# A change to a kernel

A Trainium2 kernel in raw Bass. Each change is traced through the code before it is run; then its result is given, and at the end why.

## The inputs

From the reference program:

~~~python
D_MODEL = 1024
BATCH = 1
SEQ = 256
DEPTH = 2
PLE_DIM = 256
MIX_WIDTH = D_MODEL
RET_HEAD_DIM = 128
RET_HEADS = (MIX_WIDTH // 2) // RET_HEAD_DIM
RET_WIDTH = RET_HEADS * RET_HEAD_DIM
MOBA_HEAD_DIM = 128
MOBA_HEADS = (MIX_WIDTH - RET_WIDTH) // MOBA_HEAD_DIM
MOBA_WIDTH = MOBA_HEADS * MOBA_HEAD_DIM
SPLIT_SIZES = [RET_WIDTH] * 4 + [MOBA_WIDTH] * 4
IN_WIDTH = sum(SPLIT_SIZES)
RET_CHUNK = 128
MOBA_BLOCK = 256
MOBA_TOPK = 3
MOBA_Q_CHUNK = 64
N_BUCKETS = 32
MAX_DISTANCE = 2048
ROPE_THETA = 10000.0
EPS = 1e-6
NEG_INF = -1e30
N_EVEN = (DEPTH + 1) // 2
N_ODD = DEPTH // 2
N_VRES = max(N_EVEN - 1, 0)
MIX_HALF = D_MODEL // 2
RW_WIDTH = MIX_HALF
RW_HEAD_DIM = 64
RW_HEADS = RW_WIDTH // RW_HEAD_DIM
RW_DECAY_RANK = 64
RW_ICLR_RANK = 64
RW_GATE_RANK = 128
RW_VRES_RANK = 32
RW_SHIFT_COLS = 3 * RW_WIDTH + RW_DECAY_RANK + RW_ICLR_RANK + RW_GATE_RANK
RW_LN_EPS = 64e-5
POOL_WIDTH = MIX_HALF
POOL_WINDOWS = (2, 4, 8, 16)
POOL_GROUPS = len(POOL_WINDOWS)
def setup_inputs(seed=0):
    out = dict(first_inputs(seed))
    for name, value in second_inputs(seed + 1).items():
        if name != "x":
            out[name + "_2"] = value
    return out
def setup_inputs(seed=0):
    import zlib
    import numpy as np
    out = dict(_drawn_inputs(seed))
    spreads = {}
    factors = {'ret_norm_g': 3.928,
     'q_norm_g': 8.0,
     'k_norm_g': 8.0,
     'ple_norm_g': 3.144,
     'norm_mix_g_2': 4.44,
     'norm_ffn_g_2': 4.589,
     'rw_w2_2': 5.876,
     'rw_a0_2': 5.714,
     'rw_k_k_2': 53.288,
     'rw_k_a_2': 4.792,
     'rw_ln_g_2': 59.417,
     'rw_ln_b_2': 8.0,
     'pool_scale_2': 7.602,
     'da_q_norm_2': 44.338,
     'da_k_norm_2': 21.554,
     'da_lam_q1_2': 3.786,
     'da_lam_k1_2': 4.448,
     'da_lam_q2_2': 4.761,
     'da_lam_k2_2': 3.936,
     'da_subln_2': 64.0,
     's5_a_re_2': 64.0,
     's5_a_im_2': 64.0,
     's5_log_step_2': 64.0,
     's5_b_re_2': 64.0,
     's5_b_im_2': 64.0,
     's5_c_re_2': 64.0,
     's5_c_im_2': 64.0,
     'moe_b_group_2': 8.0,
     'moe_b_expert_2': 8.0}
    for name, (base, spread) in spreads.items():
        noise = np.random.default_rng([zlib.crc32(name.encode()), seed]).standard_normal(out[name].shape)
        drawn = base * np.exp(spread * noise) if base else spread * noise
        out[name] = jnp.asarray(drawn.astype(out[name].dtype))
    for name, factor in factors.items():
        out[name] = (out[name] * factor).astype(out[name].dtype)
    return out
~~~

## The kernel

This version passes the check below. Parts that the changes do not touch are left out, as marked.

~~~python
from contextlib import ExitStack
import numpy as np
import concourse.bass as bass
from concourse import mybir
P = 128
S = 256
TT = S // P
D = 1024
KT = D // P
HALF = 512
HT = HALF // P
DEPTH = 2
# ... lines 13 to 22 left out
SP_ = 64
SC = 16
NPAIR = SG // 2
NE = 32
NG = 4
CAP = 32
HID = 512
SLOTS = 6
# ... lines 31 to 47 left out
AX = mybir.AxisListType
# ... lines 49 to 60 left out
    c["slots"] = np.tile(np.arange(CAP) + 1, (P, 2))
# ... lines 62 to 66 left out
    half = 64
# ... lines 68 to 112 left out
    where, at = {}, 0
    for k, v in consts.items():
        where[k] = (at, v.shape[1])
# ... lines 116 to 131 left out
    def __init__(self, nc, name):
        self.sem, self.n = nc.alloc_semaphore(name), 0
    def mark(self, ins):
        self.n += 1
        ins.then_inc(self.sem, 1)
    def wait(self, eng):
        eng.wait_ge(self.sem, self.n)
    def link(self, eng, ins):
        self.mark(ins)
        self.wait(eng)
class Program:
    def __init__(self, nc, A, out, wheres, ctx):
        self.nc, self.A, self.out, self.ctx = nc, A, out, ctx
# ... lines 145 to 148 left out
        self.xs = sb("x_normed", [P, TT, D])
# ... lines 150 to 156 left out
        self.small = sb("small", [P, 512])
        self.banks = ctx.enter_context(nc.psum_tensor("banks", [P, 8 * 512], F32))
        self.ps = [self.banks[:, b * 512:(b + 1) * 512] for b in range(8)]
        self.landed = [nc.alloc_semaphore(f"weights_landed_{s}") for s in range(SLOTS)]
# ... lines 161 to 163 left out
        self.dve_steps = Steps(nc, "dve_steps")
        self.pool_steps = Steps(nc, "pool_steps")
        self.chunks = []
        self.turned_from = 0
        self.sent = 0
        self.limit = 0
        self.turns = sb("moe_turns", [P, 1], I32)
        self.moe_landed = [[[nc.alloc_semaphore(f"moe{ly}_{pair}_landed_{j}") for j in range(SLOTS)]
# ... lines 172 to 174 left out
        self.s5_bc_landed = nc.alloc_semaphore("s5_b_c_landed")
# ... lines 176 to 179 left out
        self.out_written = nc.alloc_semaphore("out_written")
    def sb(self, name, shape, dt=F32):
        return self.ctx.enter_context(self.nc.sbuf_tensor(name, shape, dt))
    def sem(self, name):
        self.phase_sems.append(self.nc.alloc_semaphore(name))
        return self.phase_sems[-1]
    def end_phase(self, keep=()):
        self.nc.clear_and_free_semaphores(self.phase_sems)
        self.nc.all_engine_barrier()
        self.phase_sems, self.free_when = list(keep), {}
    def con(self, k):
        at, n = self.where_res[k]
        return self.res[:, at:at + n]
    def take(self, n):
        at = self.at
# ... lines 195 to 197 left out
    def send(self, sp, upto):
        while self.sent < min(upto, self.limit):
            i = self.sent
            src, k, n = self.chunks[i]
            if i - SLOTS in self.free_when:
                sp.wait_ge(*self.free_when[i - SLOTS])
            at = self.slot(i)
            sp.dma_start(self.ring[:, at, 0:k * n], src).then_inc(self.landed[at], 16)
            self.sent += 1
# ... lines 207 to 209 left out
        at = self.slot(i)
        pe.wait_ge(self.landed[at], 16 * sum(self.slot(j) == at for j in range(i + 1)))
        _, k, n = self.chunks[i]
# ... lines 213 to 219 left out
    sm = g.small
    ident = g.con("ident")
    def act(eng):
        for tt in range(TT):
# ... lines 224 to 233 left out
        for tt in range(TT):
# ... lines 235 to 261 left out
        ins = pe.matmul(bank, lhsT[:, k, tt * P:(tt + 1) * P], w[:, k, n], start=(k == 0), stop=(k == k_all - 1))
    return ins
class Counted:
    def __init__(self, sem, base):
        self.sem, self.base = sem, base
# ... lines 267 to 269 left out
    def __init__(self, g, sems, k, at, gain, banks):
        self.g, self.gain, self.banks = g, gain, banks
        sm = g.small
        self.part, self.eps_, self.root_, self.rstd = (sm[:, at + o:at + o + n] for o, n in ((0, 4), (4, 2), (6, 2), (8, 2)))
        self.s_sq, self.s_eps, self.s_rt, self.s_xs, self.s_tr, self.s_hT = \
            (Counted(sem, k * n) for sem, n in zip(sems, (4, 2, 2, 2, 4, 4)))
# ... lines 276 to 278 left out
        half = slice(ch * HALF, (ch + 1) * HALF)
# ... lines 280 to 318 left out
class FirstSems:
    PER_LAYER = (("prj", "projected", 16), ("ev", "evacuated", 12), ("rot", "rotated", 4), ("mean", "qk_mean", 2),
# ... lines 321 to 329 left out
        at = [FirstSems() for _ in range(DEPTH)]
        sems = {k: g.sem("first_" + name) for k, name, _ in FirstSems.PER_LAYER}
# ... lines 332 to 336 left out
def first_layers(g):
    nc, A, ps = g.nc, g.A, g.ps
    ident = g.con("ident")
    n_first = sum(n for _, n in g.where_first.values())
    consts = g.arena[:, g.arena_size - n_first:]
    con = {k: consts[:, at:at + n] for k, (at, n) in g.where_first.items()}
    g.at = 0
    bias = g.take(RH * 3 * P)
    table = g.take(4)
    gcol = [g.take(KT) for _ in range(DEPTH)]
# ... lines 347 to 364 left out
    sm = g.small
# ... lines 366 to 374 left out
    s_x = [g.sem(f"x_landed_{tt}") for tt in range(TT)]
# ... lines 376 to 392 left out
    UNITS = ((4, 0), (5, 0), (4, 1), (5, 1), (0, 0), (0, 1), (1, 0), (1, 1), (2, 0), (2, 1), (6, 0), (6, 1),
# ... lines 394 to 398 left out
    part = lambda j: (slice(None), j // 2, slice((j % 2) * HALF, (j % 2 + 1) * HALF))
# ... lines 400 to 588 left out
            def gated(q, j):
                dve.wait_ge(*q.en(j // 2 + 1))
                dve.wait_ge(*q.gs(j + 1))
                link(dve, TT_(e[part(j)], e[part(j)], sig[j % 2], ALU.mult))
                TT_(g.x[part(j)], g.x[part(j)], e[part(j)], ALU.add).then_inc(q.gu.sem, 1)
# ... lines 594 to 836 left out
def even_layer(g, c0):
    nc, A, ps = g.nc, g.A, g.ps
    g.at = 0
    ident = g.con("ident")
    cols = g.take(64)
    gcol, mu, w0, a0 = cols[:, 0:8], cols[:, 8:22], cols[:, 22:26], cols[:, 26:30]
# ... lines 843 to 851 left out
    con = {k: ec[:, at:at + n] for k, (at, n) in g.where_even.items()}
# ... lines 853 to 869 left out
    sm = g.small
# ... lines 871 to 879 left out
    T, Z = blocks(hT_flat[:, 0:1024]), blocks(hT_flat[:, 1024:2048])
    AkV = flat(a).rearrange("p (a n) -> p a n", a=TT)
    X = flat(L)[:, 0:512]
# ... lines 883 to 886 left out
    half = lambda ap, q: ap[:, q].rearrange("p a i t -> p (a i) t")
# ... lines 888 to 905 left out
    s_S, s_X, s_Xc, s_dS, s_rS, s_y = (g.sem("rwkv_" + n) for n in ("state", "X", "X_added", "dS", "r_state", "y"))
    s_ye, s_yr, s_var, s_std = (g.sem("rwkv_" + n) for n in ("y_copied", "y_read", "var", "std"))
    s_mix, s_mt, s_mT, s_w, s_add = (g.sem("even_" + n) for n in ("mixed", "mix_transposed", "mixT", "out_y", "out_x"))
    for c, n in enumerate((1, 3, 5, 7, 9)):
# ... lines 910 to 915 stand in the diff
    byp = lambda ap: ap.rearrange("p (i q e) -> p i q e", q=2, e=64)
    with nc.Block() as block:
        @block.sync
        def _(sp):
            sp.dma_start(gcol, A["even_norm_g"]).then_inc(s_gain, 16)
            for dst, name in ((mu, "rw_mu"), (w0, "rw_w0"), (a0, "rw_a0"), (k_k, "rw_k_k"),
                              (k_a, "rw_k_a"), (r_k, "rw_r_k"), (pscale, "pool_scale"), (ec, "c_even")):
                sp.dma_start(dst, A[name]).then_inc(s_par, 16)
            sp.dma_start(lora[0:64, :], A["rw_w2"][0]).then_inc(s_par, 16)
            sp.dma_start(lora[64:P, :], A["rw_a2"][0]).then_inc(s_par, 16)
# ... lines 926 to 933 left out
                sp.dma_start(dst, A["moe_weights"][0, pair, j]).then_inc(sem[j], 16)
# ... lines 935 to 938 left out
            sp.dma_start(moe_params(g), A["moe_par"][0]).then_inc(g.moe_par_landed[0], 16)
# ... lines 940 to 946 left out
# ... lines 947 to 952 stand in the diff
# ... lines 953 to 1048 left out
            router.squares(act, 1, 1)
# ... lines 1050 to 1055 stand in the diff
            TT_ = dve.tensor_tensor
# ... lines 1057 to 1190 left out
            for c in range(4):
# ... lines 1192 to 1205 left out
                    TT_(St[(c + 1) % 2], Ssum, dec(c), ALU.mult).then_inc(s_S, 1)
# ... lines 1207 to 1213 stand in the diff
                dve.wait_ge(s_w, j + 1)
                TT_(w, w, ps[j], ALU.add).then_inc(s_add, 1)
# ... lines 1216 to 1223 left out
            router.logits_out(dve, 0)
# ... lines 1225 to 1231 stand in the diff
                bank = ps[UNIT_BANK[u]]
# ... lines 1233 to 1441 left out
            router.logits(pe, 0)
# ... lines 1443 to 1450 stand in the diff
PI_B = float(np.float32(TWO_PI - PI_A))
SIN_SCALE = 6.283184
LAM_INIT = 0.8 - 0.6 * float(np.exp(-0.3))
class S5:
    def __init__(self, g, name):
        g.at = 0
        con = {k: g.take(n) for k, (at, n) in g.where_odd.items()}
        self.con = con
        self.qkg, self.subln, self.lams = g.take(P), g.take(P), g.take(256)
        self.gcol, self.dcol = g.take(KT), g.take(HT)
        self.a_re, self.a_im, self.step = (g.take(NPAIR) for _ in range(3))
        assert g.at == ODD_SMALL
        self.row_re, self.row_im, self.row_step = (g.take(HALF) for _ in range(3))
        g.at = EXTRA_AT
        self.B = g.take(SW).rearrange("p (d r a s) -> p d r a s", d=STEP, r=2, a=HT)
        of_c = lambda: g.take(2 * HALF).rearrange("p (r q c) -> p r q c", r=2, q=NPAIR)
        self.C = [of_c() for _ in range(STEP)]
        self.C_powers = g.arena[:, EXTRA_AT + SW:EXTRA_AT + 2 * SW].rearrange("p (d r q c) -> p d r q c", d=STEP, r=2, q=NPAIR)
        assert g.at == LAST_AT
        self.K = g.take(HALF).rearrange("p (a d c) -> p a d c", a=HT, d=STEP)
        names = ("t0", "th", "kk", "tmp", "turn", "sn", "cs", "rho", "rho_step", "lr", "li", "fr", "fi", "inv", "sq")
        self.col = {k: g.take(NPAIR) for k in names}
        g.at = SPLIT_AT
        self.C.append(of_c())
        self.bT = of_c()
        tile = lambda i: g.mix[:, 1024 * i:1024 * (i + 1)]
        self.cos, self.sin, self.rho, self.frac = (tile(i) for i in range(4))
        self.temps = g.hT[:, :, :].rearrange("p k t -> p (k t)")
        self.lam = g.small[:, 420:428]
        self.half_pi = g.small[:, 428:429]
# ... lines 1481 to 1487 left out
        link = g.dve_steps.link
# ... lines 1489 to 1522 left out
        link, mark = g.pool_steps.link, g.pool_steps.mark
        TT, TS = pool.tensor_tensor, pool.tensor_scalar
# ... lines 1525 to 1598 left out
def odd_layer(g, c0):
    nc, A, ps, v = g.nc, g.A, g.ps, g.s5
    ident = g.con("ident")
# ... lines 1602 to 1604 left out
    con, qkg, subln, lam = v.con, v.qkg, v.subln, v.lam
    sm = g.small
    g.at = ODD_SMALL
# ... lines 1608 to 1629 left out
    s_bu, s_bur, s_x, s_y = g.sem("s5_Bu"), g.sem("s5_Bu_read"), g.sem("s5_states"), g.sem("s5_y")
# ... lines 1631 to 1636 left out
    s_mt, s_mT, s_w, s_add = g.sem("odd_mix_transposed"), g.sem("odd_mixT"), g.sem("odd_out_y"), g.sem("odd_out_x")
    segs = (slice(0, P), slice(P, W3))
# ... lines 1639 to 1644 stand in the diff
    t4 = lambda ap: ap.rearrange("p (i c) -> p i c", i=4)
    states = lambda ap: ap.rearrange("p (q k) -> p q k", k=NK)
    x_re, x_im = quad[1], quad[0]
    with nc.Block() as block:
        @block.sync
        def _(sp):
            g.send(sp, c0 + 7)
            first, second = g.moe_landed[1][0:2]
            ring, extra = moe_ring(g, c0 + 7), g.extra
            def weights(pair, j, dst, sem):
                sp.dma_start(dst, A["moe_weights"][1, pair, j]).then_inc(sem[j], 16)
            sp.wait_ge(s_prj, 5)
            weights(0, 0, ring[0], first)
            sp.wait_ge(s_prj, 6)
            weights(0, 1, ring[1], first)
            sp.wait_ge(s_y, HT)
            weights(1, 1, extra[1][0], second)
            sp.wait_ge(s_prj, 8)
            weights(0, 2, ring[2], first)
            sp.wait_ge(s_gl, 2)
            weights(0, 3, ring[3], first)
            sp.wait_ge(s_sc, HT)
            weights(1, 0, extra[0][0], second)
            sp.wait_ge(s_on, TT)
            sp.dma_start(moe_params(g), A["moe_par"][1]).then_inc(g.moe_par_landed[1], 16)
            router.fourth(sp)
            sp.wait_ge(s_w, 3)
            weights(0, 4, ring[4], first)
# ... lines 1673 to 1678 stand in the diff
                bank = ps[UNIT_BANK[j]]
# ... lines 1680 to 1725 left out
            for tt in range(TT):
                act.wait_ge(s_mt, tt + 1)
                act.copy(g.mixT[:, 0:4, tt * P:(tt + 1) * P], ps[4 + tt].rearrange("p (k t) -> p k t", k=4)).then_inc(s_mT, 1)
# ... lines 1729 to 1735 left out
            router.squares(act, 1, 1)
# ... lines 1737 to 1742 stand in the diff
            TT_ = dve.tensor_tensor
# ... lines 1744 to 1778 left out
            for tt in range(TT):
# ... lines 1780 to 1790 left out
                dst, c_, s_ = halves(qk[:, tt, :]), halves(xc), halves(xsn)
# ... lines 1792 to 1810 left out
            for h in range(HT):
# ... lines 1812 to 1835 left out
                g.dve_steps.wait(dve)
# ... lines 1837 to 1843 left out
            link(dve, TT_(o8, o8, orstd.unsqueeze(2).to_broadcast([P, 2 * HT, P]), ALU.mult))
            dve.wait_ge(s_z, 2)
# ... lines 1846 to 1852 stand in the diff
                dve.wait_ge(s_w, j + 1)
                TT_(w, w, ps[j], ALU.add).then_inc(s_add, 1)
# ... lines 1855 to 1862 left out
            router.logits_out(dve, 0)
# ... lines 1864 to 1870 stand in the diff
                for r in range(2):
                    for i in range(4):
                        ins = pe.matmul(ps[4][32 * i:32 * i + 32, a * P:(a + 1) * P], v.bT[:, r, 4 * i + a, :],
                                        v.C_powers[:, :, r, 4 * i + a, :], start=(r == 0), stop=(r == 1),
                                        tile_position=(0, 32 * i))
# ... lines 1876 to 1909 left out
            for a in range(HT):
                for d in range(STEP):
                    for i in range(4):
                        w = slice(32 * i, 32 * i + 32)
                        pe.matmul(ps[a][w, d * NK:S], v.K[w, a, d, :],
                                  uT[w, a, 0:STEP - d, :].rearrange("p j k -> p (j k)"), start=(d == 0), stop=False,
                                  tile_position=(32 * i, 32 * i))
# ... lines 1917 to 2002 left out
# ... lines 2003 to 2010 stand in the diff
        self.g, self.ly = g, ly
        g.at = MOE_AT
        self.gcol = g.take(KT)
        sil_hid = g.take(2 * HID)
        self.sil, self.hid = sil_hid[:, 0:HID], sil_hid[:, HID:]
        at = g.at
        g.at = MOE_AT + KT
        self.wr = g.take(KT * 36).rearrange("p (k n) -> p k n", n=36)
        self.brow = g.take(36)
        self.wg = g.take(KT * 36).rearrange("p (k n) -> p k n", n=36)
        self.lg = g.take(TT * 36).rearrange("p (a n) -> p a n", a=TT)
        ge = lambda: g.take(TT * NE).rearrange("p (a n) -> p a n", a=TT)
        gr = lambda: g.take(TT * NG).rearrange("p (a n) -> p a n", a=TT)
        self.e1, self.oh1, self.oh2, self.sel = (ge() for _ in range(4))
        self.oh4, self.g4, self.v4 = (gr() for _ in range(3))
        assert g.at <= at
        g.at = at
        self.gate, self.rankm = ge(), ge()
        self.Pm = g.take(TT * 2 * CAP).rearrange("p (a e j) -> p a e j", a=TT, e=2)
        self.w1 = self.Pm.rearrange("p a e j -> p a (e j)")[:, :, 0:NE]
        self.Pg = g.take(TT * 4 * CAP).rearrange("p (a h e j) -> p a h e j", a=TT, h=2, e=2)
        self.PT = g.take(S)
# ... lines 2033 to 2050 stand in the diff
        for part in range(2):
            sp.dma_start(g.extra[3][part], g.A["moe_weights"][self.ly, 1, 3][:, part * 2048:(part + 1) * 2048])\
              .then_inc(g.moe_landed[self.ly][1][3], 16)
    def squares(self, act, tt, ch):
        half, j = slice(ch * HALF, (ch + 1) * HALF), 2 * tt + ch
        act.wait_ge(self.s_x, j + 1)
        act.activation(self.g.xs[:, tt, half], self.g.x[:, tt, half], ACT.Square,
                       accum_out=self.part[:, j:j + 1]).then_inc(self.s_sq, 1)
# ... lines 2059 to 2067 left out
    def exps(self, act):
        c2 = lambda at: self.g.small[:, at:at + 2]
        act.wait_ge(self.s_gd, 1)
# ... lines 2071 to 2079 stand in the diff
    def eps(self, dve, tt):
# ... lines 2081 to 2086 left out
    def scale_x(self, dve, tt):
        dve.tensor_scalar(self.g.xs[:, tt, :], self.g.x[:, tt, :], self.rstd[:, tt:tt + 1], None, ALU.mult).then_inc(self.s_xs, 1)
# ... lines 2089 to 2092 left out
    def select(self, dve):
        g, ps, sm = self.g, self.g.ps, self.g.small
        link = g.dve_steps.link
        c2 = lambda at: sm[:, at:at + 2]
        u2 = lambda ap, n: ap.unsqueeze(2).to_broadcast([P, TT, n])
        order = lambda n: g.con("order")[:, 0:n].unsqueeze(1).to_broadcast([P, TT, n])
        lg, e1, oh1, oh2, oh4, g4, w1, sel = self.lg, self.e1, self.oh1, self.oh2, self.oh4, self.g4, self.w1, self.sel
# ... lines 2100 to 2111 left out
        for tt in range(TT):
            g.dve_steps.mark(dve.tensor_tensor(e1v[:, tt], lge[:, tt], oh4[:, tt, :].unsqueeze(2).to_broadcast([P, NG, 8]), ALU.add))
        g.dve_steps.wait(dve)
        first_max(e1, c2(304), NE, oh1, w1)
        link(dve, dve.scalar_tensor_tensor(out=e1, in0=oh1, scalar=2 * NEG, in1=e1, op0=ALU.mult, op1=ALU.add))
        first_max(e1, c2(306), NE, oh2, w1)
# ... lines 2118 to 2123 stand in the diff
        link(dve, dve.tensor_scalar(c2(312), c2(320), 1.0, None, ALU.add))
# ... lines 2125 to 2139 stand in the diff
        link = self.g.dve_steps.link
        link(dve, dve.tensor_tensor(self.oh1, self.oh1, u2(c2(314)), ALU.mult))
        link(dve, dve.tensor_tensor(self.oh2, self.oh2, u2(c2(316)), ALU.mult))
        link(dve, dve.tensor_tensor(self.gate, self.oh1, self.oh2, ALU.add))
    def keep_clock(self, pe, n):
        ident = self.g.con("ident")
        for _ in range(n):
            pe.matmul(self.g.ps[7][:, 0:P], ident, ident, start=True, stop=True)
    def x_transposes(self, pe, tt, ch):
        pe.wait_ge(self.s_x, 2 * tt + ch + 1)
# ... lines 2150 to 2155 left out
    def logits(self, pe, tt):
        pe.wait_ge(self.s_wg, 1)
        for ch in range(2):
            pe.wait_ge(self.s_xT, 2 * tt + ch + 1)
            for kk in range(4):
                k = 4 * ch + kk
                ins = pe.matmul(self.g.ps[4 + tt][:, 0:36], self.xT[:, k, tt * P:(tt + 1) * P], self.wg[:, k, :],
                                start=(k == 0), stop=(k == KT - 1))
# ... lines 2164 to 2176 stand in the diff
        pe.matmul(ps[4][:, 64:64 + NE], before, sel[:, 0, :], start=True, stop=True)
        pe.matmul(ps[4][:, 64 + NE:64 + 2 * NE], ones, sel[:, 0, :], start=True, stop=False)
# ... lines 2179 to 2191 stand in the diff
    ring = moe_ring(g, c0)
    landed = g.moe_landed[ly]
    at_pair = ([[w] for w in ring], extra + [[ring[0]], [ring[1]]], [[ring[(j + 2) % SLOTS]] for j in range(SLOTS)])
    def up_w(where, j, e):
        parts = where[j]
        w = parts[e] if len(parts) == 2 else parts[0][:, e * 2048:(e + 1) * 2048]
        return w.rearrange("p (w k n) -> p w k n", w=2, k=2)
    def down_w(where, j):
        return where[j][0].rearrange("p (e f n) -> p e f n", e=2, f=2)
# ... lines 2201 to 2380 stand in the diff
    base = g.slot(c0 - 1) + 1
    return [g.ring[:, (base + j) % SLOTS, :] for j in range(SLOTS)]
def weight_plan(g):
    for i, (name, l, c0, c1, kt) in enumerate(ring_chunks()):
# ... lines 2385 to 2387 left out
def build(nc, A, out, wheres):
    with ExitStack() as ctx:
# ... lines 2390 to 2399 stand in the diff
    chunks = ring_chunks()
    r["ring_weights"] = np.zeros((len(chunks), P, SW), np.float32)
# ... lines 2402 to 2406 left out
    for quarter in range(4):
# ... lines 2408 to 2413 left out
    for half in range(2):
# ... lines 2415 to 2437 left out
    bT = np.zeros((2, SP_, 2, 4, HT, 2, SC), np.float32)
# ... lines 2439 to 2458 left out
        table, where = packed(consts)
# ... lines 2460 to 2462 left out
    A = {}
# ... lines 2464 to 2466 left out
        A[name] = nc.dram_tensor(f"in_{name}", a.shape, mybir.dt.from_np(a.dtype), kind="ExternalInput").ap()
# ... lines 2468 to 2471 left out
~~~

## The check

Each version is built for the chip and then run in the instruction-level simulator with its race detector on. The run must end, and the outputs must be finite and agree with the reference within bounds. A version can fail by a data race, a semaphore race, a deadlock, NaN or inf, wrong values, a read of memory that it has not written, or a refusal by the build. The simulator fills memory that was never written with NaN and refuses most reads of bytes that still belong to an earlier tile. The race detector takes semaphore waits and drains, with what follows from them, as order. Queue order serves between TensorE's matmuls and transposes, except in the row-tile case below; on another engine it does not order a compute instruction's write after an earlier compute instruction's read, whatever the distance. It also counts as data races, when nothing orders them, two engines on one PSUM bank and 32-partition quadrant, reads included; two matmuls from different row tiles of one tiling mode into one bank and quadrant; and two Pool instructions in which different Q7 cores both read or both write the same 16 partitions, the cores being counted from each operand's start partition. A wait on an engine's compute instruction covers its earlier compute instructions. Most reads of SBUF or PSUM bytes last written under another tensor's name are refused, padding included.

## Change 1, to the kernel above

~~~diff
--- before.py
+++ after.py
@@ -910,6 +910,7 @@
         g.free_when[c0 + c] = (s_prj, n)
     router = Router(g, 0)
     router.s_x = s_add
+    moe = Experts(g, 0, c0 + 7, router)
     UNIT_BANK = (4, 5, 6, 7, 4, 5, 6, 0, 1)
     TILE = (12, 4, 6, 0, 2, 8, 10)
     mu_, var, std, rstd = sm[:, 160:176], sm[:, 176:192], sm[:, 192:208], sm[:, 208:224]
@@ -947,6 +948,10 @@
             weights(1, 2, extra[2][0], second)
             sp.wait_ge(router.s_lg, TT)
             sp.dma_start(g.odd_par, A["odd_par"]).then_inc(g.odd_par_landed, 16)
+            moe.sync(sp)
+        @block.gpsimd
+        def _(pool):
+            moe.gpsimd(pool)
         @block.scalar
         def _(act):
             def copy_out(u):
@@ -1050,6 +1055,7 @@
             router.root(act, 1)
             router.copy_x(act, 1, 1)
             router.exps(act)
+            moe.scalar(act)
         @block.vector
         def _(dve):
             link, mark = g.dve_steps.link, g.dve_steps.mark
@@ -1207,7 +1213,6 @@
                 dve.wait_ge(s_S, c + 1)
             normed(0)
             normed(1)
-            router.prepare(dve)
             for j in range(4):
                 tt, ch = divmod(j, 2)
                 w = g.x[:, tt, ch * 512:(ch + 1) * 512]
@@ -1225,7 +1230,7 @@
             router.inverse(dve, 1)
             router.logits_out(dve, 1)
             router.select(dve)
-            router.gates(dve)
+            moe.vector(dve)
         @block.tensor
         def _(pe):
             def project(u):
@@ -1443,8 +1448,9 @@
             router.x_transposes(pe, 1, 1)
             router.logits(pe, 1)
             router.ranks(pe)
-    g.end_phase(router.sems)
-    return c0 + 7, router
+            moe.tensor(pe)
+    g.end_phase()
+    return c0 + 7
 MAGIC = 1.5 * 2 ** 23
 TWO_PI = 2 * np.pi
 PI_A = float(np.float32(6.28125))
@@ -1639,6 +1645,7 @@
     g.free_when[c0] = (s_prj, 2)
     router = Router(g, 1)
     router.s_x = s_add
+    moe = Experts(g, 1, c0 + 7, router)
     UNIT_BANK = (5, 6, 7, 4, 5, 6, 7, 5)
     GLU_BANK = (4, 6)
     bu = g.banks[:, 0:2048].rearrange("p (i r c) -> p i r c", i=4, r=2)
@@ -1673,6 +1680,7 @@
             sp.wait_ge(s_w, 4)
             weights(0, 5, ring[5], first)
             weights(1, 2, extra[2][0], second)
+            moe.sync(sp)
         @block.scalar
         def _(act):
             def copy_out(j):
@@ -1737,6 +1745,7 @@
             router.root(act, 1)
             router.copy_x(act, 1, 1)
             router.exps(act)
+            moe.scalar(act)
         @block.vector
         def _(dve):
             link, mark = g.dve_steps.link, g.dve_steps.mark
@@ -1846,7 +1855,6 @@
             for tt in range(TT):
                 TT_(g.mixn[:, tt, 0:HALF].rearrange("p (g e) -> p g e", e=P), o8[:, HT * tt:HT * tt + HT, :],
                     subln.unsqueeze(1).to_broadcast([P, HT, P]), ALU.mult).then_inc(s_on, 1)
-            router.prepare(dve)
             for j in range(4):
                 tt, ch = divmod(j, 2)
                 w = g.x[:, tt, ch * 512:(ch + 1) * 512]
@@ -1864,7 +1872,7 @@
             router.inverse(dve, 1)
             router.logits_out(dve, 1)
             router.select(dve)
-            router.gates(dve)
+            moe.vector(dve)
         @block.tensor
         def _(pe):
             for a in range(HT):
@@ -2003,8 +2011,9 @@
             router.x_transposes(pe, 1, 1)
             router.logits(pe, 1)
             router.ranks(pe)
-    g.end_phase(router.sems)
-    return c0 + 7, router
+            moe.tensor(pe)
+    g.end_phase()
+    return c0 + 7
 class Router:
     def __init__(self, g, ly):
         n_ = f"moe{ly}_"
@@ -2033,18 +2042,16 @@
         self.xg = g.take(KT * 2 * CAP).rearrange("p (k j) -> p k j", k=KT)
         self.hidT = g.take(4 * 2 * CAP).rearrange("p (f j) -> p f j", f=4)
         self.y = g.take(512)
-        self.zeros = self.y
-        self.closer = g.small[:, 400:401]
         assert g.at == MOE_AT + MOE_SIZE
         self.xT = g.arena[:, 0:KT * S].rearrange("p (k t) -> p k t", k=KT)
         sm = g.small
         self.part, self.eps_, self.root_, self.rstd = sm[:, 240:244], sm[:, 244:246], sm[:, 246:248], sm[:, 248:250]
         self.par_landed = g.moe_par_landed[ly]
         names = ("squares", "eps", "root", "xs", "x_transposed", "xT", "router_scaled", "logits", "logits_out", "exp_in", "exp",
-                 "selected", "ranks", "zeros", "P_ungated", "P", "sum_opened_and_P_transposed", "P_copied")
-        self.sems = [g.nc.alloc_semaphore(n_ + k) for k in names]
+                 "selected", "ranks", "turns", "P_ungated", "P", "P_transposed", "P_copied")
+        sems = [g.sem(n_ + k) for k in names]
         (self.s_sq, self.s_eps, self.s_rt, self.s_xs, self.s_tr, self.s_xT, self.s_wg, self.s_lg, self.s_lo, self.s_gd, self.s_ex,
-         self.s_sel, self.s_rk, self.s_zero, self.s_pm, self.s_P, self.s_Pt, self.s_PTc) = self.sems
+         self.s_sel, self.s_rk, self.s_turns, self.s_pm, self.s_P, self.s_Pt, self.s_PTc) = sems
         self.s_x = None
     def fourth(self, sp):
         g = self.g
@@ -2071,9 +2078,6 @@
         act.activation(self.v4, self.g4, ACT.Exp).then_inc(self.s_ex, 1)
         act.wait_ge(self.s_gd, 2)
         act.activation(c2(320), c2(318), ACT.Exp).then_inc(self.s_ex, 1)
-    def prepare(self, dve):
-        dve.memset(self.closer, 0.0).then_inc(self.s_zero, 1)
-        dve.memset(self.zeros, 0.0).then_inc(self.s_zero, 1)
     def scale_weights(self, dve):
         dve.wait_ge(self.par_landed, 16)
         dve.tensor_tensor(self.wg, self.wr, self.gcol.unsqueeze(2).to_broadcast([P, KT, 36]), ALU.mult).then_inc(self.s_wg, 1)
@@ -2118,6 +2122,13 @@
         dve.tensor_tensor(sel, oh1, oh2, ALU.add).then_inc(self.s_sel, 1)
         dve.tensor_tensor(c2(318), c2(306), c2(304), ALU.subtract).then_inc(self.s_gd, 1)
         self.scale_x(dve, 1)
+        dve.wait_ge(self.s_sel, 1)
+        dve.wait_ge(self.s_rk, 1)
+        pr = ps[4][:, 64:64 + TT * NE].rearrange("p (a n) -> p a n", a=TT)
+        link(dve, dve.scalar_tensor_tensor(out=self.rankm, in0=pr, scalar=1.0, in1=sel, op0=ALU.add, op1=ALU.mult))
+    def shares(self, dve):
+        link = self.g.dve_steps.link
+        c2 = lambda at: self.g.small[:, at:at + 2]
         dve.wait_ge(self.s_ex, 2)
         link(dve, dve.tensor_reduce(c2(308), self.v4, AX.X, ALU.add))
         link(dve, dve.reciprocal(c2(310), c2(308)))
@@ -2125,15 +2136,13 @@
         link(dve, dve.reciprocal(c2(314), c2(312)))
         link(dve, dve.tensor_tensor(c2(314), c2(314), c2(310), ALU.mult))
         link(dve, dve.tensor_tensor(c2(316), c2(314), c2(320), ALU.mult))
-        dve.wait_ge(self.s_sel, 1)
-        dve.wait_ge(self.s_rk, 1)
-        pr = ps[4][:, 64:64 + TT * NE].rearrange("p (a n) -> p a n", a=TT)
-        link(dve, dve.scalar_tensor_tensor(out=self.rankm, in0=pr, scalar=1.0, in1=sel, op0=ALU.add, op1=ALU.mult))
-        link(dve, dve.tensor_reduce(sm[:, 330:331], ps[4][:, 128:128 + NE], AX.X, ALU.max))
+    def count_turns(self, dve):
+        g, sm, link = self.g, self.g.small, self.g.dve_steps.link
         more = S // CAP - 1
+        link(dve, dve.tensor_reduce(sm[:, 330:331], g.ps[4][:, 128:128 + NE], AX.X, ALU.max))
         link(dve, dve.tensor_tensor(sm[:, 332:332 + more], sm[:, 330:331].to_broadcast([P, more]), g.con("full"), ALU.is_gt))
         link(dve, dve.tensor_reduce(sm[:, 340:341], sm[:, 332:332 + more], AX.X, ALU.add))
-        link(dve, dve.tensor_scalar(g.turns[:, :], sm[:, 340:341], 1.0, None, ALU.add))
+        dve.tensor_scalar(g.turns[:, :], sm[:, 340:341], 1.0, None, ALU.add).then_inc(self.s_turns, 1)
     def gates(self, dve):
         c2 = lambda at: self.g.small[:, at:at + 2]
         u2 = lambda ap: ap.unsqueeze(2).to_broadcast([P, TT, NE])
@@ -2164,13 +2173,8 @@
         ins.then_inc(self.s_lg, 1)
     def ranks(self, pe):
         g, ps, sel = self.g, self.g.ps, self.sel
-        pe.wait_ge(self.s_zero, 2)
-        pe.wait_ge(self.s_x, 4)
-        for b in range(4):
-            ins = pe.matmul(ps[b][:, :], self.zeros[:, 0:P], self.zeros, start=True, stop=False)
-        ins.then_inc(self.s_Pt, 1)
         pe.wait_ge(self.s_xT, 4)
-        self.keep_clock(pe, 6)
+        self.keep_clock(pe, 20)
         pe.wait_ge(self.s_lo, TT)
         pe.wait_ge(self.s_sel, 1)
         before, ones = g.con("before"), g.con("ones")
@@ -2179,13 +2183,16 @@
         pe.matmul(ps[4][:, 64 + NE:64 + 2 * NE], before, sel[:, 1, :], start=False, stop=True)
         pe.matmul(ps[4][:, 128:128 + NE], ones, sel[:, 0, :], start=True, stop=False)
         pe.matmul(ps[4][:, 128:128 + NE], ones, sel[:, 1, :], start=False, stop=True).then_inc(self.s_rk, 1)
-        self.keep_clock(pe, 10)
-def moe_layer(g, ly, c0, router):
+        self.keep_clock(pe, 5)
+class Experts:
+    def __init__(self, g, ly, c0, router):
+        self.sync, self.scalar, self.vector, self.tensor, self.gpsimd = expert_functions(g, ly, c0, router)
+def expert_functions(g, ly, c0, router):
     nc, A, ps = g.nc, g.A, g.ps
     n_ = f"moe{ly}_"
     ident = g.con("ident")
     gcol, sil, hid, gate, rankm = router.gcol, router.sil, router.hid, router.gate, router.rankm
-    Pm, Pg, PT, xg, hidT, y, closer = router.Pm, router.Pg, router.PT, router.xg, router.hidT, router.y, router.closer
+    Pm, Pg, PT, xg, hidT, y = router.Pm, router.Pg, router.PT, router.xg, router.hidT, router.y
     s_pm, s_P, s_Pt, s_PTc = router.s_pm, router.s_P, router.s_Pt, router.s_PTc
     extra = g.extra
     NP = NE // 2
@@ -2201,180 +2208,189 @@
     s_G, s_xg, s_gu = g.sem(n_ + "gathered"), g.sem(n_ + "x_copied"), g.sem(n_ + "gate_up_quarters")
     s_sl, s_h, s_ht, s_hc = (g.sem(n_ + k) for k in ("silu", "hidden", "hidden_transposed", "hidden_copied"))
     s_da, s_dn, s_yc = (g.sem(n_ + k) for k in ("down_half", "down", "y_copied"))
-    s_sub, s_fin, s_add = g.sem(n_ + "ranks_lowered"), g.sem(n_ + "sum_closed"), g.sem(n_ + "added")
-    turns = lambda eng: eng.value_load(g.turns[0:1, 0:1], min_val=1, max_val=S // CAP)
+    s_sub, s_add = g.sem(n_ + "ranks_lowered"), g.sem(n_ + "added")
+    s_sum = [g.sem(n_ + f"summed_{b}") for b in range(4)]
+    def turns(eng):
+        eng.wait_ge(router.s_turns, 1)
+        return eng.value_load(g.turns[0:1, 0:1], min_val=1, max_val=S // CAP)
     b_gu, b_dn, b_x, b_t = ps[4], ps[5], ps[6], ps[7]
     if ly == 0:
         g.s5 = S5(g, n_)
         s5_of_pool, s5_exps, s5_constants, s5_tables, s5_of_vector = s5_parameters(g, s_gu)
-    with nc.Block() as block:
+    def gpsimd(pool):
+        s5_of_pool(pool)
+    def sync(sp):
+        def released(j, n, more):
+            sp.wait_ge(*((s_gu, n * 4 + (more * 4 + j - 3)) if j < 4 else ((s_da, s_dn)[j - 4], n + more)))
+        def load(group, pair, j):
+            for part, dst in enumerate(at_pair[group][j]):
+                n = dst.shape[1]
+                sp.dma_start(dst, A["moe_weights"][ly, pair, j][:, part * n:(part + 1) * n]).then_inc(landed[group][j], 16)
+        for j in range(4, 6):
+            released(j - 4, 0, 1)
+            load(1, 1, j)
+        for j in range(SLOTS):
+            released((2, 3, 4, 5, 4, 5)[j], 0, 1 if j < 4 else 2)
+            load(2, 2, j)
         if ly == 0:
-            @block.gpsimd
-            def _(pool):
-                s5_of_pool(pool)
-        @block.sync
-        def _(sp):
-            T = turns(sp)
-            def released(j, n, more):
-                sp.wait_ge(*((s_gu, n * 4 + (more * 4 + j - 3)) if j < 4 else ((s_da, s_dn)[j - 4], n + more)))
-            def load(group, pair, j):
-                for part, dst in enumerate(at_pair[group][j]):
-                    n = dst.shape[1]
-                    sp.dma_start(dst, A["moe_weights"][ly, pair, j][:, part * n:(part + 1) * n]).then_inc(landed[group][j], 16)
-            for j in range(4, 6):
-                released(j - 4, 0, 1)
-                load(1, 1, j)
+            for dst, name in ((g.s5.B[:, 0], "s5_b"), (g.s5.C[0], "s5_c"), (g.s5.bT, "s5_bT")):
+                sp.dma_start(dst, A[name]).then_inc(g.s5_bc_landed, 16)
+        T = turns(sp)
+        with sp.Fori(0, T) as t:
+            with sp.Fori(0, NP - 3) as i:
+                for j in range(SLOTS):
+                    released(j, t * NP + i, 3)
+                    load(2, i + 3, j)
+            with sp.If(t < T - 1):
+                for pair in range(3):
+                    for j in range(SLOTS):
+                        released(j, t * NP, pair + NP)
+                        load(2, pair, j)
+        g.limit = len(g.chunks)
+        if c0 < g.limit:
             for j in range(SLOTS):
-                released((2, 3, 4, 5, 4, 5)[j], 0, 1 if j < 4 else 2)
-                load(2, 2, j)
-            if ly == 0:
-                for dst, name in ((g.s5.B[:, 0], "s5_b"), (g.s5.C[0], "s5_c"), (g.s5.bT, "s5_bT")):
-                    sp.dma_start(dst, A[name]).then_inc(g.s5_bc_landed, 16)
-            with sp.Fori(0, T) as t:
-                with sp.Fori(0, NP - 3) as i:
-                    for j in range(SLOTS):
-                        released(j, t * NP + i, 3)
-                        load(2, i + 3, j)
-                with sp.If(t < T - 1):
-                    for pair in range(3):
-                        for j in range(SLOTS):
-                            released(j, t * NP, pair + NP)
-                            load(2, pair, j)
-            g.limit = len(g.chunks)
-            if c0 < g.limit:
-                for j in range(SLOTS):
-                    sp.wait_ge(*((s_gu, T * NP * 4) if j < 4 else ((s_da, s_dn)[j - 4], T * NP)))
-                    g.send(sp, c0 + j + 1)
-            else:
-                for j in range(4):
-                    at = (slice(None), j // 2, slice((j % 2) * 512, (j % 2 + 1) * 512))
-                    sp.wait_ge(s_add, j + 1)
-                    sp.dma_start(g.out[0].rearrange("(a p) n -> p a n", p=P)[at], g.x[at]).then_inc(g.out_written, 16)
-                sp.wait_ge(g.out_written, 64)
-        @block.scalar
-        def _(act):
-            def of_pair(n):
-                act.wait_ge(s_gu, n * 4 + 4)
-                act.activation(sil[0:2 * CAP, :], b_gu[0:2 * CAP, :], ACT.Silu).then_inc(s_sl, 1)
-                act.wait_ge(s_ht, n + 1)
-                act.copy(hidT, b_t[:, 0:8 * CAP].rearrange("p (f j) -> p f j", f=4)).then_inc(s_hc, 1)
-                act.wait_ge(s_Pt, n + 2)
-                act.copy(PT, b_t[:, S:2 * S]).then_inc(s_PTc, 1)
-                act.wait_ge(s_dn, n + 1)
-                act.copy(y, b_dn[:, :]).then_inc(s_yc, 1)
-            own = 0
-            if ly == 0:
-                own = 6
-                s5_exps(act)
-                for n in range(own):
-                    of_pair(n)
-                    if n == 3:
-                        s5_constants(act)
-                    if n == 4:
-                        s5_tables(act)
-            T = turns(act)
-            with act.Fori(0, T * NP - own) as i:
-                of_pair(i + own)
-        @block.vector
-        def _(dve):
-            slots = g.con("slots").rearrange("p (e j) -> p e j", e=2).unsqueeze(1).to_broadcast([P, TT, 2, CAP])
-            of_pair = lambda ap, i: ap[:, :, bass.ds(i * 2, 2)].unsqueeze(3).to_broadcast([P, TT, 2, CAP])
-            def pick(i):
-                dve.tensor_tensor(Pm, slots, of_pair(rankm, i), ALU.is_equal).then_inc(s_pm, 1)
-            def before_hidden(i, n):
-                dve.wait_ge(s_G, n + 1)
-                dve.tensor_tensor(xg, b_x[:, :].rearrange("p (k j) -> p k j", k=KT),
-                                  gcol.unsqueeze(2).to_broadcast([P, KT, 2 * CAP]), ALU.mult).then_inc(s_xg, 1)
-                dve.wait_ge(s_pm, n + 1)
-                dve.wait_ge(s_Pt, n + 1)
-                for h in range(2):
-                    dve.tensor_tensor(Pg[:, :, h], Pm, of_pair(gate, i), ALU.mult).then_inc(s_P, 1)
-                dve.wait_ge(s_P, n * 2 + 2)
-            def hidden(n):
-                dve.wait_ge(s_sl, n + 1)
-                dve.tensor_tensor(hid[0:2 * CAP, :], sil[0:2 * CAP, :], b_gu[2 * CAP:4 * CAP, :], ALU.mult).then_inc(s_h, 1)
-            pick(0)
-            if ly == 0:
-                s5_of_vector(dve)
-            with dve.Fori(0, turns(dve)) as t:
-                with dve.Fori(0, NP - 1) as i:
-                    before_hidden(i, t * NP + i)
-                    pick(i + 1)
-                    hidden(t * NP + i)
-                before_hidden(NP - 1, t * NP + (NP - 1))
-                dve.tensor_scalar(rankm, rankm, float(-CAP), None, ALU.add).then_inc(s_sub, 1)
-                dve.wait_ge(s_sub, t + 1)
-                pick(0)
-                hidden(t * NP + (NP - 1))
+                sp.wait_ge(*((s_gu, T * NP * 4) if j < 4 else ((s_da, s_dn)[j - 4], T * NP)))
+                g.send(sp, c0 + j + 1)
+        else:
             for j in range(4):
-                v = g.x[:, j // 2, (j % 2) * 512:(j % 2 + 1) * 512]
-                dve.wait_ge(s_fin, j + 1)
-                dve.tensor_tensor(v, v, ps[j][:, :], ALU.add).then_inc(s_add, 1)
-            dve.wait_ge(s_add, 4)
-        @block.tensor
-        def _(pe):
-            def gather(n):
-                pe.wait_ge(s_pm, n + 1)
-                for k in range(KT):
-                    for tt in range(TT):
-                        ins = pe.matmul(b_x[:, k * 2 * CAP:(k + 1) * 2 * CAP], g.xs[:, tt, k * P:(k + 1) * P],
-                                        Pm[:, tt].rearrange("p e j -> p (e j)"), start=(tt == 0), stop=(tt == TT - 1))
-                ins.then_inc(s_G, 1)
-            def gate_up(quarter, group, m):
-                where = at_pair[group]
-                pe.wait_ge(landed[group][quarter], 16 * len(where[quarter]) * (m + 1))
-                for k in range(2):
-                    for which in range(2):
-                        for e in range(2):
-                            q = (2 * which + e) * CAP
-                            ins = pe.matmul(b_gu[q:q + CAP, :], xg[:, 2 * quarter + k, e * CAP:(e + 1) * CAP],
-                                            up_w(where, quarter, e)[:, which, k, :], start=(quarter == 0 and k == 0),
-                                            stop=(quarter == 3 and k == 1), tile_position=(0, q))
-                ins.then_inc(s_gu, 1)
-            def down(half, group, m):
-                pe.wait_ge(landed[group][4 + half], 16 * (m + 1))
-                for f in range(2):
-                    for nh in range(2):
-                        for e in range(2):
-                            q = (2 * nh + e) * CAP
-                            ins = pe.matmul(b_dn[q:q + CAP, :], hidT[:, 2 * half + f, e * CAP:(e + 1) * CAP],
-                                            down_w(at_pair[group], 4 + half)[:, e, f, nh * 512:(nh + 1) * 512],
-                                            start=(half == 0 and f == 0), stop=(half == 1 and f == 1), tile_position=(0, q))
-                return ins
-            def of_pair(n, group, m):
-                pe.wait_ge(s_xg, n + 1)
-                for quarter in range(4):
-                    gate_up(quarter, group, m)
-                gather(n + 1)
-                pe.wait_ge(s_h, n + 1)
-                for f in range(4):
-                    turn = pe.matmul if f == 0 else pe.transpose
-                    ins = turn(b_t[:, f * 2 * CAP:(f + 1) * 2 * CAP], hid[0:2 * CAP, f * P:(f + 1) * P],
-                               ident[0:2 * CAP, 0:2 * CAP])
-                ins.then_inc(s_ht, 1)
-                pe.wait_ge(s_P, n * 2 + 2)
-                pe.wait_ge(s_hc, n + 1)
+                at = (slice(None), j // 2, slice((j % 2) * 512, (j % 2 + 1) * 512))
+                sp.wait_ge(s_add, j + 1)
+                sp.dma_start(g.out[0].rearrange("(a p) n -> p a n", p=P)[at], g.x[at]).then_inc(g.out_written, 16)
+            sp.wait_ge(g.out_written, 64)
+    def scalar(act):
+        def of_pair(n):
+            act.wait_ge(s_gu, n * 4 + 4)
+            act.activation(sil[0:2 * CAP, :], b_gu[0:2 * CAP, :], ACT.Silu).then_inc(s_sl, 1)
+            act.wait_ge(s_ht, n + 1)
+            act.copy(hidT, b_t[:, 0:8 * CAP].rearrange("p (f j) -> p f j", f=4)).then_inc(s_hc, 1)
+            act.wait_ge(s_Pt, n + 1)
+            act.copy(PT, b_t[:, S:2 * S]).then_inc(s_PTc, 1)
+            act.wait_ge(s_dn, n + 1)
+            act.copy(y, b_dn[:, :]).then_inc(s_yc, 1)
+        own = 0
+        if ly == 0:
+            own = 6
+            for n in range(own):
+                of_pair(n)
+                if n == 0:
+                    s5_exps(act)
+                if n == 3:
+                    s5_constants(act)
+                if n == 4:
+                    s5_tables(act)
+        T = turns(act)
+        with act.Fori(0, T * NP - own) as i:
+            of_pair(i + own)
+    def vector(dve):
+        slots = g.con("slots").rearrange("p (e j) -> p e j", e=2).unsqueeze(1).to_broadcast([P, TT, 2, CAP])
+        of_pair = lambda ap, i: ap[:, :, bass.ds(i * 2, 2)].unsqueeze(3).to_broadcast([P, TT, 2, CAP])
+        def pick(i):
+            dve.tensor_tensor(Pm, slots, of_pair(rankm, i), ALU.is_equal).then_inc(s_pm, 1)
+        def gathered(n):
+            for h in range(2):
+                dve.wait_ge(s_G, n * 2 + (h + 1))
+                k = slice(4 * h, 4 * h + 4)
+                dve.tensor_tensor(xg[:, k, :], b_x[:, 256 * h:256 * h + 256].rearrange("p (k j) -> p k j", k=4),
+                                  gcol[:, k].unsqueeze(2).to_broadcast([P, 4, 2 * CAP]), ALU.mult).then_inc(s_xg, 1)
+        def gated(i, n):
+            dve.wait_ge(s_pm, n + 1)
+            for h in range(2):
+                dve.tensor_tensor(Pg[:, :, h], Pm, of_pair(gate, i), ALU.mult).then_inc(s_P, 1)
+            dve.wait_ge(s_P, n * 2 + 2)
+        def hidden(n):
+            dve.wait_ge(s_sl, n + 1)
+            dve.tensor_tensor(hid[0:2 * CAP, :], sil[0:2 * CAP, :], b_gu[2 * CAP:4 * CAP, :], ALU.mult).then_inc(s_h, 1)
+        def advance(i, n, of_next, of_second):
+            hidden(n)
+            gathered(n + 1)
+            dve.wait_ge(s_Pt, n + 1)
+            gated(of_next, n + 1)
+            pick(of_second)
+        pick(0)
+        router.shares(dve)
+        gathered(0)
+        router.gates(dve)
+        gated(0, 0)
+        pick(1)
+        router.count_turns(dve)
+        if ly == 0:
+            s5_of_vector(dve)
+        T = turns(dve)
+        with dve.Fori(0, T) as t:
+            with dve.Fori(0, NP - 2) as i:
+                advance(i, t * NP + i, i + 1, i + 2)
+            dve.tensor_scalar(rankm, rankm, float(-CAP), None, ALU.add).then_inc(s_sub, 1)
+            dve.wait_ge(s_sub, t + 1)
+            advance(NP - 2, t * NP + (NP - 2), NP - 1, 0)
+            advance(NP - 1, t * NP + (NP - 1), 0, 1)
+        for j in range(4):
+            v = g.x[:, j // 2, (j % 2) * 512:(j % 2 + 1) * 512]
+            dve.wait_ge(s_sum[j], T * NP)
+            dve.tensor_tensor(v, v, ps[j][:, :], ALU.add).then_inc(s_add, 1)
+        dve.wait_ge(s_add, 4)
+    def tensor(pe):
+        def gather(n):
+            pe.wait_ge(s_pm, n + 1)
+            for k in range(KT):
                 for tt in range(TT):
-                    ins = pe.transpose(b_t[:, S + tt * P:S + (tt + 1) * P], Pg[:, tt].rearrange("p h e j -> p (h e j)"), ident)
-                ins.then_inc(s_Pt, 1)
-                down(0, group, m).then_inc(s_da, 1)
-                down(1, group, m).then_inc(s_dn, 1)
-                pe.wait_ge(s_PTc, n + 1)
-                pe.wait_ge(s_yc, n + 1)
-                for tt in range(TT):
-                    for nh in range(2):
-                        r = slice(nh * 2 * CAP, (nh + 1) * 2 * CAP)
-                        pe.matmul(ps[2 * tt + nh][:, :], PT[r, tt * P:(tt + 1) * P], y[r, :],
-                                  start=False, stop=False, skip_group_check=True)
-            gather(0)
-            T = turns(pe)
-            of_pair(0, 0, 0)
-            of_pair(1, 1, 0)
-            with pe.Fori(0, T * NP - 2) as i:
-                of_pair(i + 2, 2, i)
-            for b in range(4):
-                pe.matmul(ps[b][:, 0:1], ident, closer, start=False, stop=True).then_inc(s_fin, 1)
-    g.end_phase()
+                    ins = pe.matmul(b_x[:, k * 2 * CAP:(k + 1) * 2 * CAP], g.xs[:, tt, k * P:(k + 1) * P],
+                                    Pm[:, tt].rearrange("p e j -> p (e j)"), start=(tt == 0), stop=(tt == TT - 1))
+                if k % 4 == 3:
+                    ins.then_inc(s_G, 1)
+        def gate_up(quarter, group, m):
+            where = at_pair[group]
+            pe.wait_ge(landed[group][quarter], 16 * len(where[quarter]) * (m + 1))
+            for k in range(2):
+                for which in range(2):
+                    for e in range(2):
+                        q = (2 * which + e) * CAP
+                        ins = pe.matmul(b_gu[q:q + CAP, :], xg[:, 2 * quarter + k, e * CAP:(e + 1) * CAP],
+                                        up_w(where, quarter, e)[:, which, k, :], start=(quarter == 0 and k == 0),
+                                        stop=(quarter == 3 and k == 1), tile_position=(0, q))
+            ins.then_inc(s_gu, 1)
+        def down(half, group, m):
+            pe.wait_ge(landed[group][4 + half], 16 * (m + 1))
+            for f in range(2):
+                for nh in range(2):
+                    for e in range(2):
+                        q = (2 * nh + e) * CAP
+                        ins = pe.matmul(b_dn[q:q + CAP, :], hidT[:, 2 * half + f, e * CAP:(e + 1) * CAP],
+                                        down_w(at_pair[group], 4 + half)[:, e, f, nh * 512:(nh + 1) * 512],
+                                        start=(half == 0 and f == 0), stop=(half == 1 and f == 1), tile_position=(0, q))
+            return ins
+        def of_pair(n, group, m, opens=False):
+            for quarter in range(4):
+                if quarter % 2 == 0:
+                    pe.wait_ge(s_xg, n * 2 + (quarter // 2 + 1))
+                gate_up(quarter, group, m)
+            gather(n + 1)
+            pe.wait_ge(s_h, n + 1)
+            for f in range(4):
+                turn = pe.matmul if f == 0 else pe.transpose
+                ins = turn(b_t[:, f * 2 * CAP:(f + 1) * 2 * CAP], hid[0:2 * CAP, f * P:(f + 1) * P],
+                           ident[0:2 * CAP, 0:2 * CAP])
+            ins.then_inc(s_ht, 1)
+            pe.wait_ge(s_P, n * 2 + 2)
+            pe.wait_ge(s_hc, n + 1)
+            for tt in range(TT):
+                ins = pe.transpose(b_t[:, S + tt * P:S + (tt + 1) * P], Pg[:, tt].rearrange("p h e j -> p (h e j)"), ident)
+            ins.then_inc(s_Pt, 1)
+            down(0, group, m).then_inc(s_da, 1)
+            down(1, group, m).then_inc(s_dn, 1)
+            pe.wait_ge(s_PTc, n + 1)
+            pe.wait_ge(s_yc, n + 1)
+            for tt in range(TT):
+                for nh in range(2):
+                    r = slice(nh * 2 * CAP, (nh + 1) * 2 * CAP)
+                    pe.matmul(ps[2 * tt + nh][:, :], PT[r, tt * P:(tt + 1) * P], y[r, :], start=opens, stop=True,
+                              skip_group_check=True).then_inc(s_sum[2 * tt + nh], 1)
+        gather(0)
+        of_pair(0, 0, 0, opens=True)
+        of_pair(1, 1, 0)
+        T = turns(pe)
+        with pe.Fori(0, T * NP - 2) as i:
+            of_pair(i + 2, 2, i)
+    return sync, scalar, vector, tensor, gpsimd if ly == 0 else None
 def moe_params(g):
     return g.arena[:, MOE_AT:MOE_AT + KT + KT * 36 + 36]
 def moe_ring(g, c0):
@@ -2390,10 +2406,8 @@
         g = Program(nc, A, out, wheres, ctx)
         weight_plan(g)
         c = first_layers(g)
-        c, router = even_layer(g, c)
-        moe_layer(g, 0, c, router)
-        c, router = odd_layer(g, c)
-        moe_layer(g, 1, c, router)
+        c = even_layer(g, c)
+        odd_layer(g, c)
 def laid_out(inputs):
     a = {k: np.asarray(v) for k, v in inputs.items()}
     r = {k: a[k] for k in ("x", "p", "ret_norm_g", "q_norm_g", "k_norm_g", "rel_bias", "ple_norm_g")}
~~~

### Trace

1. Hunks in order.
 - even_layer: `Experts(g, 0, c0 + 7, router)` is built before the Block, and its sync, gpsimd, scalar, vector and tensor parts are appended to the layer's streams. `prepare` leaves the vector stream, and `gates` moves into the experts' vector part. The barrier between the layer and its experts is gone.
 - odd_layer: the same, without a gpsimd part.
 - Router: `zeros` and `closer` are removed. Semaphores come from `g.sem`, and `s_turns` replaces `s_zero`.
 - `select` now ends at `rankm`. `shares` and `count_turns` are split off, the latter reading `ps[4][:, 128:160]`.
 - `ranks`: the four opening matmuls on banks 0 to 3 are removed, and keep_clock counts change.
 - Experts: `s_sum` per bank replaces `s_fin`; `s_G` and `s_xg` count halves; gating runs one pair ahead; `s5_exps` moves after pair 0; pair 0 opens the sums with `start=True`.
 - build: `moe_layer` calls are dropped.

2. Bank opening. Removed waits in `ranks` are `s_zero` 2 and `s_x` 4. Are banks 0 to 3 still read by the vector add when pair 0 writes them? `x_transposes(pe, 1, 1)` has `pe.wait_ge(self.s_x, 2 * tt + ch + 1)`, which is 4, and it stands earlier on the same engine. Each bank gets exactly one matmul per pair, 128 partitions by 512 columns. `start=True` on pair 0 therefore clears and overwrites a whole bank, and later ones with `start=False` add. `stop=True` has no effect on the written bits, as the Trainium skill's PSUM page says of last_mm. This opening holds.

3. Sum closing. Bank j gets T*16 increments of `s_sum[j]`, and the vector engine waits `s_sum[j]` >= T*NP with NP = 16. The last matmul into that bank is covered. Closed by that wait.

4. Half counts. Gather(n) increments `s_G` after k = 3 and k = 7, giving 2n+1 and 2n+2. `gathered(n)` waits n*2+1 and n*2+2, and increments `s_xg` likewise. Tensor waits are `n * 2 + (quarter // 2 + 1)`: 1 for quarters 0 and 1, 2 for quarters 2 and 3. A quarter reads k = 2*quarter and 2*quarter+1, so quarters 0 and 1 use k 0 to 3. Counts agree. For n = 7 they are 15 and 16, for n = 15 they are 31 and 32.

5. Selection matrices. Vector prologue: pick(0), shares, gathered(0), gates, gated(0, 0), pick(1), count_turns. pick(1) overwrites Pm after `s_G` 2 (gather 0 finished) and after `s_P` 2 (gating finished). Gather(1) waits `s_pm` 2. In advance(0): hidden(0), gathered(1), `s_Pt` 1, gated, pick(2), so Pg is rewritten only after its transposes. The turn's end lowers rankm after pick(15), then picks 0 and 1 of the next turn. The order is sound.

6. Overlay of router scratch with sil and hid. After gcol, `sil` covers 0 to 511 and `hid` 512 to 1023. The router takes wr 0-287, brow 288-323, wg 324-611, lg 612-683, e1 684-747, oh1 748-811, oh2 812-875, sel 876-939. Could the silu of pair 0 overwrite oh1 or oh2 while `gates` reads them? They lie in the `hid` half, which only `hidden(0)` writes, later on the vector engine after waits. wr and wg were consumed by the logits. No overlap remains in time.

7. PSUM bank 4 after the split. `b_gu` is `ps[4]`. The ranks put their totals in the same bank: `pe.matmul(ps[4][:, 128:128 + NE], ones, sel[:, 1, :], ...).then_inc(self.s_rk, 1)`. In the former order both vector reads of what `ranks` writes in that bank, `pr` and the `tensor_reduce` of columns 128 to 159, stood before the first pick, so the gate-up matmuls could not start earlier. Which reads keep that protection?
 - `pr` for rankm: in `select`, linked, before pick(0). Gather(0) waits `s_pm` 1, and gate_up follows it. Protected.
 - The maximum: `link(dve, dve.tensor_reduce(sm[:, 330:331], g.ps[4][:, 128:128 + NE], AX.X, ALU.max))` in `count_turns`, called after `gathered(0)`, `gates`, `gated(0, 0)` and `pick(1)`.

8. Tensor side at that time. `gather(0)`, then `of_pair(0, 0, 0, opens=True)`: `pe.wait_ge(s_xg, 1)`, then gate_up(0) waits `landed[0][0]` >= 16 and writes `b_gu[q:q + CAP, :]` with q = 0, 32, 64, 96 across all 512 columns, `start=True`. `s_xg` 1 comes from the first half of `gathered(0)`, ahead of the reduction. The landed semaphore belongs to a DMA. Does any wait of gate_up(0) to (3) name something after the reduction? Quarters 2 and 3 wait `s_xg` 2, also before it. The first later vector-dependent waits are `s_pm` 2 in gather(1), also before `count_turns`, and `s_h` 1, after all four quarters.

9. So columns 128 to 159 of bank 4 are overwritten by gate-up partial sums with no order against the vector read. In the other direction, `count_turns` only waits on vector steps. Between `s_xg` 1 and the reduction lie another xg multiply, the gate operations, two Pg products and a pick, so the matmuls very probably run first or concurrently. Even if the read came first, no semaphore orders it before the matmul. The same bank and quadrant are shared by two engines, and the count of turns would be taken from activations.

10. Remaining places. Activation order: `s5_exps` now follows of_pair(0), whose `s_ht` 1 needs `hidden(0)`, which follows `s5_of_vector`. If that function waits on the exponentials there is a cycle, but its lines are left out. The pool function now begins without a barrier, and its waits are left out as well. The number of live semaphores grows, and the total cannot be formed. Old `free_when` entries name `s_prj`, which is still live and already reached.

11. Weighing. Steps 2 to 6 hold. Steps 7 to 9 give an unordered vector read and tensor write on bank 4, present in both layers whatever the timing. It is met at layer 0's first pair. The hidden parts in step 10 could add a cycle or a refusal but show neither. The forecast is a data race on PSUM bank 4, between the `count_turns` reduction and the gate-up matmuls of pair 0.

Verdict before the run: it fails with a data race (chance of passing: 4 in 100).

### Result

The version failed with a data race.

~~~text
PsumBankConflict: PSUM bank conflict (core 0): DVE READ(banks) and the earlier PE WRITE(banks) both use PSUM bank 6, partitions 0-31, and nothing orders them: the earlier instruction is PE instruction #1858 and engine DVE is only synchronized with PE instructions through #1850.
Prior Instruction I-4250 :  PE Matmult out=[dt.float32@banks_set+3520:[[4096, 128], [1, 64]]] in=[dt.float32@arena_set+4004:[[16960, 128], [1, 64]], dt.float32@x_normed_set+1920:[[2048, 128], [1, 128]]] start_tensor_calc=False stop_tensor_calc=True tile_size=(128, 128) tile_position=(0, 0)  update:S[moe0_gathered]++1
Current Instruction I-2803 : DVE TensorTensor wait:S[moe0_gathered]>=1 out=[dt.float32@arena_set+4580:[[16960, 128], [1, 256]]] in=[dt.float32@banks_set+3072:[[4096, 128], [1, 256]], dt.float32@arena_set+2780:[[16960, 128], [1, 4], [0, 64]]] op=AluOpType.mult  update:S[moe0_x_copied]++1
~~~

## Trying a fix

The trace missed this; step 4 checks only the counts. The PE write I-4250 (#1858) goes to banks offset 3520 = 6 * 512 + 448: k = 7, tt = 1 of `gather(0)`. DVE's I-2803 reads 256 columns from 3072 after `moe0_gathered` >= 1, which covers PE through #1850, the k = 3 end. Eight matmuls still write bank 6. The split wait `dve.wait_ge(s_G, n * 2 + (h + 1))` set this off: disjoint columns still share bank and quadrant. Both halves must wait for 2n + 2; banks 0 to 7 all have uses, so splitting banks is harder. The same slip is `count_turns` reading bank 4 beside gate-up (steps 7 to 9); its reduction belongs in `select`. Also, `rankm` is lowered with no wait on pick(15)'s read; `s_pm` is then 16t + 16.

~~~diff
--- before.py
+++ after.py
@@ -2127,4 +2127,5 @@
         pr = ps[4][:, 64:64 + TT * NE].rearrange("p (a n) -> p a n", a=TT)
         link(dve, dve.scalar_tensor_tensor(out=self.rankm, in0=pr, scalar=1.0, in1=sel, op0=ALU.add, op1=ALU.mult))
+        link(dve, dve.tensor_reduce(sm[:, 330:331], ps[4][:, 128:128 + NE], AX.X, ALU.max))
     def shares(self, dve):
         link = self.g.dve_steps.link
@@ -2140,5 +2141,4 @@
         g, sm, link = self.g, self.g.small, self.g.dve_steps.link
         more = S // CAP - 1
-        link(dve, dve.tensor_reduce(sm[:, 330:331], g.ps[4][:, 128:128 + NE], AX.X, ALU.max))
         link(dve, dve.tensor_tensor(sm[:, 332:332 + more], sm[:, 330:331].to_broadcast([P, more]), g.con("full"), ALU.is_gt))
         link(dve, dve.tensor_reduce(sm[:, 340:341], sm[:, 332:332 + more], AX.X, ALU.add))
@@ -2288,6 +2288,6 @@
             dve.tensor_tensor(Pm, slots, of_pair(rankm, i), ALU.is_equal).then_inc(s_pm, 1)
         def gathered(n):
+            dve.wait_ge(s_G, n * 2 + 2)
             for h in range(2):
-                dve.wait_ge(s_G, n * 2 + (h + 1))
                 k = slice(4 * h, 4 * h + 4)
                 dve.tensor_tensor(xg[:, k, :], b_x[:, 256 * h:256 * h + 256].rearrange("p (k j) -> p k j", k=4),
@@ -2320,4 +2320,5 @@
             with dve.Fori(0, NP - 2) as i:
                 advance(i, t * NP + i, i + 1, i + 2)
+            dve.wait_ge(s_pm, t * NP + NP)
             dve.tensor_scalar(rankm, rankm, float(-CAP), None, ALU.add).then_inc(s_sub, 1)
             dve.wait_ge(s_sub, t + 1)
~~~

With 2n + 2 the whole gather is finished before either bank 6 read, and the next gather waits behind both `s_xg` counts. The maximum is taken before pick(0), hence before gate-up can start. The new `s_pm` wait names picks already issued, so it cannot block. The main risk is hidden code: `s5_exps` now follows pair 0, whose `hidden(0)` follows `s5_of_vector`; a wait there on the exponentials would deadlock. The pool part also lost its barrier. Chance of passing: 62 in 100.

The patched version passed the check.

The run confirms a passing version; it was not run on a chip. The patch cures the bank 6 conflict. It gives up the overlap of the first multiply with the gather's second half, though `s_xg` still counts halves; no wait now stops at the `s_G` count reached after k = 3, though 2n + 2 includes it. No run tested the bank 4 and `rankm` hunks alone. The forecast's deadlock over `s5_exps`, a guess at left-out lines, did not occur.

## Why change 1 failed

The rule stated with the check, and by the Trainium skill's PSUM page, goes by bank and quadrant, not by address. Before the change, one increment after k = 7 preceded one read of all of `b_x`. A chip would likely be harmed (not run): that page reports PSUM_COLLISION and mostly wrong data for colliding readers, even at disjoint columns.

The trace in hindsight. The forecast of a data race was right, but steps 7 to 9 decided it with another pair of instructions than the reported one. Step 4 counted 2n+1 and 2n+2 correctly but never asked which bank the two halves share.

Step 11 is false in "Steps 2 to 6 hold" and in naming "a data race on PSUM bank 4" as the fault to be reported; the reported one is in bank 6.

Step 5 is also false where it says "The order is sound": at the end of a turn, queue order on the vector engine does not order the lowering of `rankm` after the read by `pick(15)`. No run shown reports this race. The bank 4 race of steps 7 to 9 is real by the printed lines, though no run reports it either. The patched version closes both.

Step 10 rested on left-out lines. The failing version was built and ran as far as the race, so no semaphore shortage arose. The patched version keeps `s5_exps` after pair 0 and passed, so that order closes no cycle.

To carry over. When one completion signal of a PSUM result is split so that a reader may start on the first part, check which bank and quadrant the remaining matmuls write. Disjoint columns of one bank and quadrant still conflict when two engines access them with nothing to order the accesses.
